# Reworked start of layer A: deeper weight prefetch through reused early buffers, loads of x tied to the weight stream, and a new schedule for building h

A Trainium2 kernel in Tile, reviewed for correctness before it was run.

## The reference

~~~python
import math, functools
import jax, jax.numpy as jnp
from jax import lax
import numpy as np
D_MODEL = 1024
BATCH = 1
SEQ = 128
DEPTH = 2
DEC_BATCH = 1
DEC_SEQ = 512
PAST_LEN = 128
GRID_W = 64
N_MIXERS = 2
N_A_LAYERS = (DEPTH + 1) // 2
N_B_LAYERS = DEPTH // 2
EXPAND = 2
E_WIDTH = EXPAND * D_MODEL
CHUNK_A = 128
G_A = 8
H_B = 8
D_K = 128
D_V = E_WIDTH // H_B
KW = H_B * D_K
VW = H_B * D_V
CONV_K = 5
CHUNK_B = 64
B_IN_WIDTH = 2 * KW + 2 * VW + 4 * H_B
DEEPNORM_ALPHA = (2.0 * DEPTH) ** 0.25
DEEPNORM_BETA = (8.0 * DEPTH) ** -0.25
LN_EPS = 1e-6
POS_BASE = 10000.0
kernel_name = "hybrid_gmlp_deltanet_diffusion_step"
def layer_norm(x, g, b):
    xf = x.astype(jnp.float32)
    mu = jnp.mean(xf, axis=-1, keepdims=True)
    var = jnp.mean(jnp.square(xf - mu), axis=-1, keepdims=True)
    return ((xf - mu) * lax.rsqrt(var + LN_EPS) * g.astype(jnp.float32) + b.astype(jnp.float32)).astype(x.dtype)
def l2norm(x):
    return x * lax.rsqrt(jnp.sum(jnp.square(x), axis=-1, keepdims=True) + LN_EPS)
def sincos_1d(pos, dim):
    omega = 1.0 / (POS_BASE ** (jnp.arange(dim // 2, dtype=jnp.float32) / (dim // 2)))
    ang = pos.astype(jnp.float32)[:, None] * omega[None, :]
    return jnp.concatenate([jnp.sin(ang), jnp.cos(ang)], axis=-1)
def grid_pos_embed(n_tokens):
    rows = n_tokens // GRID_W
    e_row = sincos_1d(jnp.arange(rows), D_MODEL // 2)
    e_col = sincos_1d(jnp.arange(GRID_W), D_MODEL // 2)
    emb = jnp.concatenate([
        jnp.broadcast_to(e_row[:, None, :], (rows, GRID_W, D_MODEL // 2)),
        jnp.broadcast_to(e_col[None, :, :], (rows, GRID_W, D_MODEL // 2))], axis=-1)
    return emb.reshape(rows * GRID_W, D_MODEL)
def adaln(cond, w, b):
    mod = jax.nn.silu(cond) @ w + b
    return jnp.split(mod[:, None, :], 3, axis=-1)
def chunk_mlp_mixer(h, w_in, v_ln_g, v_ln_b, w_s, b_s, w_out):
    B, N, _ = h.shape
    u, v, z = jnp.split(h @ w_in, 3, axis=-1)
    u = jax.nn.gelu(u)
    v = layer_norm(jax.nn.gelu(v), v_ln_g, v_ln_b)
    nc = N // CHUNK_A
    v = v.reshape(B, nc, CHUNK_A, G_A, E_WIDTH // G_A)
    mixed = jnp.einsum('gpq,bcqgd->bcpgd', w_s, v) + b_s.T[None, None, :, :, None]
    mixed = mixed.reshape(B, N, E_WIDTH)
    return (u * mixed * jax.nn.silu(z)) @ w_out
def short_conv(x, w):
    C = x.shape[-1]
    pad = CONV_K // 2
    return lax.conv_general_dilated(
        x, w[:, None, :].astype(x.dtype), window_strides=(1,), padding=[(pad, pad)],
        dimension_numbers=('NWC', 'WIO', 'NWC'), feature_group_count=C)
def gated_delta_chunked(q, k, v, g, beta, s0):
    B, N, H, _ = q.shape
    nc = N // CHUNK_B
    def to_chunks(t):
        t = t.reshape((B, nc, CHUNK_B) + t.shape[2:])
        return jnp.moveaxis(t, 3, 2)
    qc, kc, vc, gc, bc = (to_chunks(t) for t in (q, k, v, g, beta))
    gcum = jnp.cumsum(gc, axis=-1)
    idx = jnp.arange(CHUNK_B)
    tril_strict = idx[:, None] > idx[None, :]
    tril_incl = idx[:, None] >= idx[None, :]
    diff = gcum[..., :, None] - gcum[..., None, :]
    decay = jnp.exp(jnp.where(tril_incl, diff, -jnp.inf))
    kb = kc * bc[..., None]
    A = jnp.where(tril_strict, jnp.einsum('bnhid,bnhjd->bnhij', kb, kc) * decay, 0.0)
    lhs = A + jnp.eye(CHUNK_B, dtype=A.dtype)
    rhs = jnp.concatenate([vc * bc[..., None], kb * jnp.exp(gcum)[..., None]], axis=-1)
    sol = lax.linalg.triangular_solve(lhs, rhs, left_side=True, lower=True)
    u_c, w_c = sol[..., :D_V], sol[..., D_V:]
    qk = jnp.where(tril_incl, jnp.einsum('bnhid,bnhjd->bnhij', qc, kc) * decay, 0.0)
    q_dec = qc * jnp.exp(gcum)[..., None]
    k_dec = kc * jnp.exp(gcum[..., -1:] - gcum)[..., None]
    g_last = jnp.exp(gcum[..., -1])
    def step(S, xs):
        qk_i, qd_i, kd_i, u_i, w_i, gl_i = xs
        v_new = u_i - jnp.einsum('bhcd,bhde->bhce', w_i, S)
        o = jnp.einsum('bhcd,bhde->bhce', qd_i, S) + jnp.einsum('bhij,bhje->bhie', qk_i, v_new)
        S = S * gl_i[..., None, None] + jnp.einsum('bhcd,bhce->bhde', kd_i, v_new)
        return S, o
    xs = tuple(jnp.moveaxis(t, 1, 0) for t in (qk, q_dec, k_dec, u_c, w_c, g_last))
    s_fin, o = lax.scan(step, s0, xs)
    o = jnp.moveaxis(jnp.moveaxis(o, 0, 1), 3, 2).reshape(B, N, H, D_V)
    return o, s_fin
def delta_mixer(h, s0_f, s0_b, w_in, conv_w, A_log, dt_bias, norm_g, w_out):
    B, N, _ = h.shape
    proj = h @ w_in
    qkv, z, ab = jnp.split(proj, [2 * KW + VW, 2 * KW + 2 * VW], axis=-1)
    qkv = jax.nn.silu(short_conv(qkv, conv_w)).astype(jnp.float32)
    q, k, v = jnp.split(qkv, [KW, 2 * KW], axis=-1)
    q = l2norm(q.reshape(B, N, H_B, D_K)) * (D_K ** -0.5)
    k = l2norm(k.reshape(B, N, H_B, D_K))
    v = v.reshape(B, N, H_B, D_V)
    ab = ab.astype(jnp.float32).reshape(B, N, 2, 2, H_B)
    g = -jnp.exp(A_log.astype(jnp.float32)) * jax.nn.softplus(ab[:, :, 0] + dt_bias.astype(jnp.float32))
    beta = jax.nn.sigmoid(ab[:, :, 1])
    o_f, s_f = gated_delta_chunked(q, k, v, g[:, :, 0], beta[:, :, 0], s0_f.astype(jnp.float32))
    flip = lambda t: jnp.flip(t, axis=1)
    o_b, s_b = gated_delta_chunked(flip(q), flip(k), flip(v), flip(g[:, :, 1]), flip(beta[:, :, 1]),
                                   s0_b.astype(jnp.float32))
    o = o_f + flip(o_b)
    o = o * lax.rsqrt(jnp.mean(jnp.square(o), axis=-1, keepdims=True) + LN_EPS) * norm_g.astype(jnp.float32)
    y = o.reshape(B, N, VW).astype(h.dtype) * jax.nn.silu(z)
    return y @ w_out, s_f.astype(h.dtype), s_b.astype(h.dtype)
def run_trunk(x, cond, init_states, w_ada, b_ada, ln_g, ln_b,
              a_w_in, a_ln_g, a_ln_b, a_w_s, a_b_s, a_w_out,
              b_w_in, b_conv_w, b_A_log, b_dt_bias, b_norm_g, b_w_out):
    finals = []
    for i in range(DEPTH):
        shift, scale, gate = adaln(cond, w_ada[i], b_ada[i])
        h = x * (1.0 + scale) + shift
        j = i // N_MIXERS
        if i % N_MIXERS == 0:
            y = chunk_mlp_mixer(h, a_w_in[j], a_ln_g[j], a_ln_b[j], a_w_s[j], a_b_s[j], a_w_out[j])
        else:
            y, s_f, s_b = delta_mixer(h, init_states[:, j, 0], init_states[:, j, 1], b_w_in[j], b_conv_w[j],
                                      b_A_log[j], b_dt_bias[j], b_norm_g[j], b_w_out[j])
            finals.append(jnp.stack([s_f, s_b], axis=1))
        x = layer_norm(DEEPNORM_ALPHA * x + gate * y, ln_g[i], ln_b[i])
    return x, jnp.stack(finals, axis=1)
def setup_inputs(seed: int = 0) -> dict:
    key = jax.random.key(seed)
    ks = jax.random.split(key, 24)
    nrm = lambda k, shape, s: jax.random.normal(k, shape, jnp.float32) * s
    dt = jnp.exp(jax.random.uniform(ks[20], (N_B_LAYERS, 2, H_B), jnp.float32,
                                    math.log(1e-3), math.log(1e-1)))
    return {
        "x_prompt": nrm(ks[0], (BATCH, SEQ, D_MODEL), 1.0),
        "x_sample": nrm(ks[1], (DEC_BATCH, DEC_SEQ, D_MODEL), 1.0),
        "state_delta": nrm(ks[2], (DEC_BATCH, N_B_LAYERS, 2, H_B, D_K, D_V), 0.1),
        "c": nrm(ks[3], (DEC_BATCH, D_MODEL), 1.0),
        "c_ctx": nrm(ks[4], (D_MODEL,), 1.0),
        "w_ada": nrm(ks[5], (DEPTH, D_MODEL, 3 * D_MODEL), D_MODEL ** -0.5),
        "b_ada": nrm(ks[6], (DEPTH, 3 * D_MODEL), 0.02),
        "ln_g": 1.0 + nrm(ks[7], (DEPTH, D_MODEL), 0.02),
        "ln_b": nrm(ks[8], (DEPTH, D_MODEL), 0.02),
        "a_w_in": nrm(ks[9], (N_A_LAYERS, D_MODEL, 3 * E_WIDTH), D_MODEL ** -0.5),
        "a_ln_g": 1.0 + nrm(ks[10], (N_A_LAYERS, E_WIDTH), 0.02),
        "a_ln_b": nrm(ks[11], (N_A_LAYERS, E_WIDTH), 0.02),
        "a_w_s": nrm(ks[12], (N_A_LAYERS, G_A, CHUNK_A, CHUNK_A), CHUNK_A ** -0.5),
        "a_b_s": 1.0 + nrm(ks[13], (N_A_LAYERS, G_A, CHUNK_A), 0.02),
        "a_w_out": nrm(ks[14], (N_A_LAYERS, E_WIDTH, D_MODEL), DEEPNORM_BETA * E_WIDTH ** -0.5),
        "b_w_in": nrm(ks[15], (N_B_LAYERS, D_MODEL, B_IN_WIDTH), D_MODEL ** -0.5),
        "b_conv_w": nrm(ks[16], (N_B_LAYERS, CONV_K, 2 * KW + VW), CONV_K ** -0.5),
        "b_A_log": jnp.log(jax.random.uniform(ks[17], (N_B_LAYERS, 2, H_B), jnp.float32, 1.0, 16.0)),
        "b_dt_bias": dt + jnp.log(-jnp.expm1(-dt)),
        "b_norm_g": 1.0 + nrm(ks[18], (N_B_LAYERS, D_V), 0.02),
        "b_w_out": nrm(ks[19], (N_B_LAYERS, VW, D_MODEL), DEEPNORM_BETA * VW ** -0.5),
    }
def reference(x_prompt, x_sample, state_delta, c, c_ctx, w_ada, b_ada, ln_g, ln_b,
              a_w_in, a_ln_g, a_ln_b, a_w_s, a_b_s, a_w_out,
              b_w_in, b_conv_w, b_A_log, b_dt_bias, b_norm_g, b_w_out):
    trunk = functools.partial(run_trunk, w_ada=w_ada, b_ada=b_ada, ln_g=ln_g, ln_b=ln_b,
                              a_w_in=a_w_in, a_ln_g=a_ln_g, a_ln_b=a_ln_b, a_w_s=a_w_s, a_b_s=a_b_s,
                              a_w_out=a_w_out, b_w_in=b_w_in, b_conv_w=b_conv_w, b_A_log=b_A_log,
                              b_dt_bias=b_dt_bias, b_norm_g=b_norm_g, b_w_out=b_w_out)
    zero_states = jnp.zeros((x_prompt.shape[0], N_B_LAYERS, 2, H_B, D_K, D_V), x_prompt.dtype)
    y_prompt, new_state_delta = trunk(x_prompt, c_ctx[None, :], zero_states)
    x_lat = x_sample + grid_pos_embed(x_sample.shape[1]).astype(x_sample.dtype)[None]
    y_sample, _ = trunk(x_lat, c, state_delta)
    return (y_prompt, y_sample, new_state_delta)
_first_inputs = setup_inputs
def setup_inputs(seed=0):
    import zlib
    import numpy as np
    out = dict(_first_inputs(seed))
    spreads = {}
    factors = {'state_delta': 4.034, 'a_ln_g': 8.0, 'a_ln_b': 8.0, 'a_b_s': 8.0, 'b_norm_g': 8.0}
    for name, (base, spread) in spreads.items():
        noise = np.random.default_rng([zlib.crc32(name.encode()), seed]).standard_normal(out[name].shape)
        drawn = base * np.exp(spread * noise) if base else spread * noise
        out[name] = __import__('jax').numpy.asarray(drawn.astype(out[name].dtype))
    for name, factor in factors.items():
        out[name] = (out[name] * factor).astype(out[name].dtype)
    return out
_narrow_inputs = setup_inputs
def setup_inputs(seed=0):
    out = dict(_narrow_inputs(seed))
    wider = {'a_ln_g': 3.7, 'a_ln_b': 3.45, 'a_b_s': 3.52, 'b_norm_g': 4.04}
    for name, times in wider.items():
        mean = out[name].mean()
        out[name] = (mean + times * (out[name] - mean)).astype(out[name].dtype)
    return out
_drawn_inputs = setup_inputs
def setup_inputs(seed=0):
    import zlib
    import numpy as np
    out = dict(_drawn_inputs(seed))
    spreads = {}
    factors = {}
    for name, (base, spread) in spreads.items():
        noise = np.random.default_rng([zlib.crc32(name.encode()), seed]).standard_normal(out[name].shape)
        drawn = base * np.exp(spread * noise) if base else spread * noise
        out[name] = __import__('jax').numpy.asarray(drawn.astype(out[name].dtype))
    for name, factor in factors.items():
        out[name] = (out[name] * factor).astype(out[name].dtype)
    return out
~~~

## The kernel before

This version passed the check below.

Parts that the change does not touch are left out, as marked.

~~~python
import contextlib
import concourse.bass as bass
import concourse.tile as tile
from concourse import mybir
F32 = mybir.dt.float32
F32R = mybir.dt.float32r
F16 = mybir.dt.float16
AF = mybir.ActivationFunctionType
ALU = mybir.AluOpType
PSUM = bass.MemoryType.PSUM
P = 128
D = 1024
E = 2048
KC = D // P
EC = E // P
NPR = 128
NSA = 512
NT = NPR + NSA
TT = NT // P
HALF = NT // 2
H = 8
DV = 256
CONV = 5
PADN = NT + 2
LN_EPS = 1e-6
ALPHA = (2.0 * 2) ** 0.25
GA = 0.7978845608028654
GB = 0.044715
LV = 7
COUNT = {"pp": 2, "pt": 3, "px": 1, "ps": 2}
WHERE = ("pp", "pp", "pt", "pt", "pt"), ("px", "ps", "ps", "pp", "pp", "pt")
RAWS = 3
HIS = 2
RESW = 3
OSB, OYB = 2, 8
NORMSPLIT = 640
MANUAL = {mybir.EngineType.PE, mybir.EngineType.SP}
OB = 8
AB, A16B, TUB, YB, NB, GB_ = (1, 1), (1, 2), (1, 2), (1, 2), (1, 1), (2, 4)
GROUPS = (0,), (1, 4), (2, 3)
KVB = 4
SCAN = (0.0, 1.0)
STEPS = ((0, 0), (0, 1)), ((1, 0), (4, 1)), ((2, 0), (3, 1)), ((3, 0), (2, 1)), ((4, 0), (1, 1))
RB, SB = 4, 4
NORM_LEN = 1.0
CONV_AT, CONV_LEN, POST_AT, POST_LEN, NORM_AT, GATE_AT, GATE_STEP = 1.0, 1.0, 2.0, 1.0, 0.4, 1.5, 0.6
CAT, CLEN = 0.0, 0.9
CSTEP = CLEN / 40 * 4
EARLY = 2
TAIL, LEFT = 6, 768
TAILA, LOA = 6, (0, 1)
VLO = 0, 1, 2
FLAG = 2
NFIRST, AHEAD0, XAHEAD, GSQ = 9, 10, 4, 3
HAT = 0, 2
VACT = 0, 2
GATES = (-1.9, -1.75)
GE = (-1.75, -1.3), (-1.3, -0.6)
GRB = 6
KLEN = 1.5
CFIRST = 0, .9
GWHO = 0, 2, 0, 1
NSPLIT = 4
SPLIT_AT = (1, 2)
def f32(ap):
    return ap.bitcast(F32)
def tok(c):
    s = 0 if c == 0 else 2 + c * P
    return slice(s, s + P)
ZW, ZPOS = (1, 2, 3, 4, 5, 6, 6, 6), 0
START = 2, 0.3, 1
PIECES = {"scan": 24, "chunk": 40, "norm_o": 4, "gate_z": 4, "conv": 8, "post_k": 13,
          "post_q": 7, "post_v": 5, "gates": 7, "gates_e": 26, "residual": 16}
def stages():
    n = 6
    parts = []
    for w in range(-2, H + 1):
        at = lambda d: 0 <= w + d < H
        add = lambda f, arg, t0, t1, k=None: parts.append((f, arg, k or PIECES[f], w + t0, w + t1))
        slots = [("head", w + 2, q) for q in range(4) if at(2)]
        slots[ZPOS:ZPOS] = [("z", h, q) for h in range(H) if ZW[h] == w for q in (4, 5)]
        start = START[w + 2] if w + 2 < len(START) else 0
        wide = (n - start) / len(slots) if slots else 0
        for i, (kind, h, q) in enumerate(slots):
            i = start + i * wide
# ... lines 86 to 95 left out
        if 0 <= w - RESW < 4:
            add("residual", (w - RESW,), 0, 1)
        if at(0):
            add("scan", (w,), *SCAN)
        if at(1):
            for i, cs in enumerate(GROUPS):
                c0, c1 = CFIRST if w < 0 else (CAT, CAT + CLEN)
                step = (c1 - c0) / CLEN * CSTEP
                add("chunk", (w + 1, cs), c0 + i * step, c1 + i * step)
        if at(-1):
            add("norm_o", (w - 1,), NORM_AT / n, (NORM_AT + NORM_LEN) / n)
            for j in range(2):
                add("gate_z", (w - 1, 4 + j), (GATE_AT + GATE_STEP * j) / n, (GATE_AT + 0.5 + GATE_STEP * j) / n)
    return parts
def turns(parts):
    return sorted((f + (k + 0.5) / n * (t - f), i) for i, (_, _, n, f, t) in enumerate(parts)
                  for k in range(n))
class Stream:
    def __init__(self, k, pool, raws, his, lo_engines):
        self.k, self.pool, self.raws, self.his = k, pool, raws, his
        self.lo_engines = lo_engines
        self.items, self.raw, self.parts, self.size, self.at = [], [], [], [], 0
        self.first, self.ahead, self.late = [], raws, {}
        self.split_ahead = his
        self.lo_at = {}
    def add(self, ap, split=True):
        self.items.append((ap, split))
    def load_to(self, last):
        k, nc = self.k, self.k.nc
        while len(self.raw) < min(last, len(self.items)):
            ap, split = self.items[len(self.raw)]
            size = 1
            for d in ap.shape[1:]:
                size *= d
            if len(self.raw) < len(self.first):
                w = self.first[len(self.raw)]
            else:
                w = k.t(self.pool, [P, D], F32, "wraw", bufs=self.raws)
            dst = w[:, 0:size]
            if len(ap.shape) == 3:
                dst = dst.rearrange("p (a b) -> p a b", a=ap.shape[1])
            nc.sync.dma_start(dst, ap)
            self.raw.append(w)
            self.size.append(size)
            self.parts.append(None)
    def split_to(self, last):
        for i in range(max(0, self.at - 1), min(last, len(self.raw))):
            if self.items[i][1] and self.parts[i] is None:
                for _ in self.pieces(i, 1):
                    pass
    def pieces(self, i, n):
        if i >= len(self.raw) or not self.items[i][1] or self.parts[i] is not None:
            return
        k = self.k
        if i in self.late:
            hl = self.late[i]()
        else:
            hl = [k.t(self.pool, [P, D], F32R, x, bufs=self.his) for x in ("whi", "wlo")]
        self.parts[i] = hl
        eng = self.lo_at.get(i) or self.lo_engines[i % len(self.lo_engines)]
        m = self.size[i] // n
        for j in range(n):
            sl = slice(j * m, (j + 1) * m)
            k.split(hl[0][:, sl], hl[1][:, sl], self.raw[i][:, sl], eng)
            yield
    def take(self, n=1, lazy=False):
        self.load_to(self.at + self.ahead)
        self.split_to(self.at + (n if lazy else self.split_ahead))
        out = [self.parts[i] or self.raw[i] for i in range(self.at, self.at + n)]
        self.at += n
        return out[0] if n == 1 else out
class Places:
    def __init__(self, **kw):
        self.__dict__.update(kw)
class Trunk:
    def __init__(self, tc, a, o):
        self.tc, self.nc, self.a, self.o = tc, tc.nc, a, o
        self.n = 0
    def name(self, s):
        self.n += 1
        return f"{s}_{self.n}"
    def t(self, pool, shape, dt, tag, bufs=None):
        kw = {} if bufs is None else {"bufs": bufs}
        return pool.tile(shape, dt, tag=tag, name=self.name(tag), **kw)
    def pool(self, name, bufs=1, **kw):
        return self.tc.tile_pool(name=name, bufs=bufs, reuse_waits="tile", **kw)
    def dram(self, shape, name):
        return self.tc.dram_tile(shape, F32, name=self.name(name))
    def split(self, hi, lo, src, e_lo=None):
        self.nc.scalar.copy(hi, src)
        (e_lo or self.nc.vector).tensor_tensor(lo, src, f32(hi), op=ALU.subtract)
    def mm3(self, out, l_hi, l_lo, r_hi, r_lo, start, stop):
        mm = self.nc.tensor.matmul
# ... lines 189 to 195 left out
        ve = self.t(sp, [P, n], F32, f"ve{n}")
        nc.vector.tensor_scalar(ve, var, eps, None, op0=ALU.add)
        r = self.t(sp, [P, n], F32, f"rs{n}")
        nc.gpsimd.tensor_tensor(r, ve, self.mhalf[:, 0:n], op=ALU.pow)
        return r
    def gelu2(self, sp, dst, u, n):
        nc = self.nc
        sq = self.t(sp, [P, 512], F32, "gsq", bufs=GSQ)[:, 0:n]
        nc.scalar.activation(sq, u, AF.Square)
        nc.gpsimd.tensor_scalar(sq, sq, GB, 1.0, op0=ALU.mult, op1=ALU.add)
        nc.vector.tensor_tensor(sq, u, sq, op=ALU.mult)
        nc.scalar.activation(sq, sq, AF.Tanh, scale=GA)
        nc.vector.scalar_tensor_tensor(dst, sq, 1.0, u, op0=ALU.add, op1=ALU.mult)
    def constants(self, cp, keep):
        nc, a, t = self.nc, self.a, self.t
        load = nc.sync.dma_start
        self.cT = t(cp, [P, KC, 2], F32, "cT")
        load(self.cT, a["cT"])
        self.ws.load_to(2)
        self.sel2 = t(cp, [P, 2], F32, "sel2")
        load(self.sel2, a["sel2"])
        b_adaT = t(cp, [P, 2, KC, 2], F32, "badaT")
        load(b_adaT, a["b_adaT"])
        self.posr = self.spare[:, 0:32].rearrange("p (a b) -> p a b", a=4)
        load(self.posr, a["posr"])
        self.posc = self.spare[:, 32:288].rearrange("p (a b) -> p a b", a=4)
        load(self.posc, a["posc"])
        self.sil = t(cp, [P, KC, 32], F32, "sil")
        nc.vector.memset(self.sil, 0.0)
        th = t(cp, [P, KC, 2], F32, "silth")
        nc.scalar.activation(th, self.cT, AF.Tanh, scale=0.5)
        nc.vector.tensor_scalar(th, th, 0.5, 0.5, op0=ALU.mult, op1=ALU.add)
        nc.vector.tensor_tensor(self.sil[:, :, 0:2], th, self.cT, op=ALU.mult)
        self.b_ada1 = t(cp, [P, 2, KC, 2], F32, "bada1")
        nc.vector.tensor_copy(self.b_ada1[:, :, :, 0], b_adaT[:, :, :, 0])
        nc.vector.tensor_scalar(self.b_ada1[:, :, :, 1], b_adaT[:, :, :, 1], 1.0, None, op0=ALU.add)
        self.mhalf = t(keep, [P, 8], F32, "mhalf")
        nc.vector.memset(self.mhalf, -0.5)
        self.st = t(keep, [P, 2, KC, 2, 2], F32, "st")
    def late_constants(self, cp):
        nc, a, t = self.nc, self.a, self.t
        self.ident = t(cp, [P, P], F32, "ident")
        nc.sync.dma_start(self.ident, a["ident"])
        self.gate_d = [self.dram([2, D], "gate") for _ in range(2)]
        self.n1 = [self.dram([P, D], "n1") for _ in range(TT)]
        self.x1 = [self.dram([P, D], "x1") for _ in range(TT)]
    def mod_block(self, sp, pp):
        nc, t = self.nc, self.t
        ps = t(pp, [P, 512], F32, "pmod")
        wa = self.ws.take(2)
        for i in range(2):
            w = wa[i].rearrange("p (k n) -> p k n", k=4)
# ... lines 248 to 252 left out
        return m
    def mod_shift_scale(self, sp, pp, layer, kc):
        nc = self.nc
        m = self.mod_block(sp, pp)
        yield
        pt = self.t(pp, [P, 512], F32, "pmod")
        for s in range(2):
            nc.tensor.matmul(pt[:, 2 * s : 2 * s + 2], m[:, s * P : (s + 1) * P], self.sel2, start=True, stop=True)
        for s in range(2):
            nc.vector.tensor_scalar(self.st[:, layer, kc, s, :], pt[:, 2 * s : 2 * s + 2],
                                    self.b_ada1[:, layer, kc, s : s + 1], None, op0=ALU.add)
    def mod_gate(self, sp, pp, layer, blk):
        nc, t = self.nc, self.t
        m = self.mod_block(sp, pp)
        yield
        pg = t(pp, [P, 512], F32, "pmod")
        nc.tensor.matmul(pg[0:2, 0:256], self.sel2, m, start=True, stop=True)
        g = t(sp, [2, 256], F32, "grow")
        cols = slice(blk * 256, (blk + 1) * 256)
        b = t(sp, [2, 256], F32, "gb")
        nc.sync.dma_start(b, self.a["b_adag"][layer : layer + 1, cols].broadcast_to([2, 256]))
        nc.vector.tensor_tensor(g, pg[0:2, 0:256], b, op=ALU.add)
        nc.sync.dma_start(self.gate_d[layer][:, cols], g)
    def make_h(self, sp, pp, kc):
        nc, t = self.nc, self.t
        while len(self.xs) < min(KC, kc + XAHEAD):
            self.xs.append(self.xall[:, len(self.xs) * NT : (len(self.xs) + 1) * NT])
            nc.sync.dma_start(self.xs[-1], self.a["xT"][len(self.xs) - 1])
        x = self.xs[kc]
        yield from self.mod_shift_scale(sp, pp, 0, kc)
        st = self.st[:, 0, kc]
        xs = x[:, NPR:NT].rearrange("p (r c) -> p r c", r=8)
        if kc < 4:
            pos = self.posr[:, kc, :, None].broadcast_to([P, 8, 64])
        else:
            pos = self.posc[:, kc - 4, None, :].broadcast_to([P, 8, 64])
        nc.vector.tensor_tensor(xs, xs, pos, op=ALU.add)
        for c, sl in ((0, slice(0, NPR)), (1, slice(NPR, NT))):
            nc.vector.tensor_scalar(x[:, sl], x[:, sl], st[:, 1, c : c + 1], st[:, 0, c : c + 1],
                                    op0=ALU.mult, op1=ALU.add)
        self.split(self.hT_hi[:, kc, :], self.hT_lo[:, kc, :], x)
    def layer_a(self, py):
        tc, nc, a, t, pool = self.tc, self.nc, self.a, self.t, self.pool
        with pool("a_v") as pv, pool("a_c") as pc:
            early = t(pv, [P, TT, E], F32, "vh").rearrange("p a b -> p (a b)")
            self.xall = early[:, 0 : KC * NT]
            self.ws.first += [early[:, KC * NT + i * D : KC * NT + (i + 1) * D] for i in range(5)]
            wsT = t(pc, [P, 8, P], F32, "wsT")
            bmap = t(pc, [P, EC, P], F32, "bmap")
            glnT = t(pc, [P, EC], F32, "glnT")
            stats = t(pc, [P, TT, 4, 6], F32, "stats")
            with (pool("a_pv", 6, space=PSUM) as ppv, pool("a_pm", 2, space=PSUM) as ppm,
                  pool("a_r") as pr_, pool("a_sv", 3) as ps_):
                lbT = t(pr_, [P, EC], F32, "lbT")
                bs = t(pr_, [P, 8, P], F32, "bs")
                ones = t(pr_, [P, P], F32, "ones")
                self.xs = []
                for blk in range(4):
                    pt = [t(ppv, [P, 512], F32, "pacc") for _ in range(TT)]
                    for kc in range(KC):
                        if (blk, kc) == (0, 0):
                            for _ in self.make_h(ps_, ppm, 0):
                                pass
                        if kc % 2 == 0:
                            w_hi, w_lo = (w.rearrange("p (k n) -> p k n", k=2) for w in self.ws.take())
                        coming = self.make_h(ps_, ppm, kc + 1) if blk == 0 and kc + 1 < KC else iter(())
                        for i in range(TT):
                            if i in HAT:
                                next(coming, None)
                            sl = slice(i * P, (i + 1) * P)
                            self.mm3(pt[i], self.hT_hi[:, kc, sl], self.hT_lo[:, kc, sl],
                                     w_hi[:, kc % 2, :], w_lo[:, kc % 2, :], kc == 0, kc == KC - 1)
                    if blk == 0:
                        vh = t(pv, [P, TT, E], F32, "vh")
                        self.ws.ahead = self.ws.raws
                        nc.sync.dma_start(wsT, a["wsT"])
                        nc.sync.dma_start(glnT, a["a_gT"])
                        nc.sync.dma_start(lbT, a["a_bT"])
                        nc.sync.dma_start(bs, a["a_bs"].rearrange("o (g n) -> o g n", g=8).broadcast_to([P, 8, P]))
                        nc.vector.tensor_scalar(lbT, lbT, 0.25, None, op0=ALU.mult)
                        nc.vector.tensor_scalar(bs, bs, 0.25, None, op0=ALU.mult)
                        nc.vector.memset(ones, 1.0)
                        nc.vector.tensor_scalar(glnT, glnT, 0.25, None, op0=ALU.mult)
                        self.late_constants(self.cp)
                    for i in range(TT):
                        dst = vh[:, i, blk * 512 : (blk + 1) * 512]
                        self.gelu2(ps_, dst, pt[i], 512)
                        nc.vector.bn_stats(stats[:, i, blk, :], dst)
                    if blk == 3:
                        for i in range(TT):
                            mv = t(ps_, [P, 2], F32, "mv")
                            nc.vector.bn_aggr(mv, stats[:, i])
                            r = self.rstd(ps_, mv[:, 1:2], 4.0 * LN_EPS)
                            if i in VACT:
                                nc.scalar.activation(vh[:, i, :], vh[:, i, :], AF.Identity, scale=r,
                                                     bias=self.shift(ps_, mv[:, 0:1], r))
                            else:
                                nc.vector.tensor_scalar(vh[:, i, :], vh[:, i, :], mv[:, 0:1], r,
                                                        op0=ALU.subtract, op1=ALU.mult)
                    if blk == 1:
                        for n in range(2):
                            pr = t(ppm, [P, 512], F32, "pmod")
                            nc.tensor.matmul(pr, ones, wsT[:, 4 * n : 4 * n + 4, :], start=True, stop=True)
                            rs = pr.rearrange("p (g n) -> p g n", g=4)
                            for j in range(8):
                                c = 8 * n + j
                                nc.vector.scalar_tensor_tensor(bmap[:, c, :], rs[:, j // 2, :], lbT[:, c : c + 1],
                                                               bs[:, c // 2, :], op0=ALU.mult, op1=ALU.add)
                y = t(py, [P, EC, NT], F32, "y")
                adas = [(0, KC + b) for b in range(4)] + [(1, b) for b in range(KC + 4)]
                acc = lambda: t(ppv, [P, 512], F32, "pacc")
                for c in range(EC):
                    pu = []
                    for s in range(2):
                        w_hi, w_lo = (w.rearrange("p (k n) -> p k n", k=KC) for w in self.ws.take())
                        for n in range(2):
                            p = acc()
                            for kc in range(KC):
                                sl = slice(n * HALF, (n + 1) * HALF)
                                self.mm3(p[:, 0:HALF], w_hi[:, kc, :], w_lo[:, kc, :],
                                         self.hT_hi[:, kc, sl], self.hT_lo[:, kc, sl], kc == 0, kc == KC - 1)
                            pu.append(p[:, 0:HALF])
                    layer, blk = adas[c]
                    mod = (self.mod_shift_scale(ps_, ppm, layer, blk) if blk < KC
                           else self.mod_gate(ps_, ppm, layer, blk - KC))
                    next(mod)
                    g2 = t(ps_, [P, NT], F32, "xT")
                    th = t(ps_, [P, NT], F32, "thz", bufs=2)
                    for n in range(2):
                        sl = slice(n * HALF, (n + 1) * HALF)
                        self.gelu2(ps_, g2[:, sl], pu[n], HALF)
                        z = pu[2 + n]
                        nc.scalar.activation(th[:, sl], z, AF.Tanh, scale=0.5)
                        nc.vector.scalar_tensor_tensor(th[:, sl], th[:, sl], 1.0, z, op0=ALU.add, op1=ALU.mult)
                    nc.gpsimd.tensor_tensor(g2, g2, th, op=ALU.mult)
                    mx = t(ps_, [P, NT], F32, "mx", bufs=1)
                    for i0, n in ((0, 3), (3, 2)):
                        px = acc()
# ... lines 391 to 397 left out
                    nc.vector.tensor_tensor(y[:, c, :], mx, g2, op=ALU.mult)
                    next(mod, None)
        return y
    def out_phase(self, layer, o):
# ... lines 402 to 405 left out
        for hf in range(2):
            for c in range(2):
                nc.sync.dma_start(gates[hf][:, c, :], self.gate_d[layer][c : c + 1, hf * 512 : (hf + 1) * 512]
                                  .broadcast_to([P, 512]))
        early = []
        for hf in range(2):
            if layer:
                self.ws.lo_engines = [nc.vector]
            pt = [[(slice(512 // n * j, 512 // n * (j + 1)), o.acc(hf, i + j)) for j in range(n)]
                  for i in range(TT) for n in (1 + hf * (i == TT - 1),)]
            def mms(i, kc, ys, w, part):
                sl = slice(i * P, (i + 1) * P)
                for cols, p in part:
                    self.mm3(p[:, 0 : cols.stop - cols.start], ys[0][:, sl], ys[1][:, sl],
                             w[0][:, kc % 2, cols], w[1][:, kc % 2, cols], kc == 0, kc == EC - 1)
            def done(i, cols, p):
                n = cols.stop - cols.start
                at = hf * 512 + cols.start
                res = rt[i][:, at : at + n]
                tmp = t(o.ps, [P, 512], F32, "otmp", bufs=2)[:, 0:n]
                nc.vector.tensor_tensor(tmp, p[:, 0:n], gates[hf][:, min(i, 1), cols], op=ALU.mult)
                eng = nc.vector if hf else nc.gpsimd
                eng.tensor_tensor(res, res, tmp, op=ALU.add)
                if hf:
                    count(i, at, n)
            def count(i, at, n):
                for k in range(at, at + n, 256):
                    nc.vector.bn_stats(stats[:, i, k // 256, :], rt[i][:, k : k + 256])
            tail = 0 if hf == 0 else o.tail
            for kc in range(EC - tail):
                if kc % 2 == 0:
                    w = [x.rearrange("p (k n) -> p k n", k=2) for x in self.ws.take()]
                if hf == 1 and kc == EC - tail - 2 and tail > 4:
                    self.ws.ahead, self.ws.split_ahead = tail // 2 + 1, tail // 2
                ys = early.pop(0) if early else o.get(hf, kc)
                for i in range(TT):
                    mms(i, kc, ys, w, pt[i])
                if hf == 1 and 2 <= kc < 2 + TT:
                    count(kc - 2, 0, 512)
                if hf == 0 and kc < TT:
                    self.load_residual(o, layer, kc, rt[kc])
            if tail:
                w2 = [[x[:, 0:D].rearrange("p (k n) -> p k n", k=2) for x in self.ws.take()] for _ in range(tail // 2)]
                yy = [o.get(hf, kc) for kc in range(EC - tail, EC)]
            if hf == 0:
                self.ws.load_to(self.ws.at + self.ws.ahead)
                self.ws.split_to(self.ws.at + self.ws.split_ahead)
                early = [o.get(1, kc) for kc in range(EARLY)]
            ends = []
            for i in range(TT):
# ... lines 456 to 459 left out
                if hf == 1:
                    mv = t(o.ps, [P, 2], F32, "omv", bufs=2)
                    nc.vector.bn_aggr(mv, stats[:, i])
                    r = self.rstd(o.ps, mv[:, 1:2], LN_EPS)
                    ends.append(o.finish(i, rt[i], mv[:, 0:1], r))
                    next(ends[i], None)
                    if i >= o.lag:
                        next(ends[i - o.lag], None)
            for end in ends:
                next(end, None)
    def shift(self, sp, mean, r):
        nm = self.t(sp, [P, 1], F32, "onm", bufs=2)
# ... lines 472 to 489 left out
    def out_a(self, y):
        nc, a, t = self.nc, self.a, self.t
        lnT = t(self.ca, [P, 2, KC], F32, "lnT")
        nc.sync.dma_start(lnT, a["lnT"])
        gs = t(self.ca, [P, KC, 2], F32, "gs")
# ... lines 495 to 499 left out
        with (self.pool("o_pa", 6, space=PSUM) as ppa, self.pool("o_pt", 2, space=PSUM) as pp,
# ... lines 501 to 506 left out
            o.acc = lambda hf, i: t(ppa, [P, 512], F32, "pacc")
            def get(hf, kc):
                hi, lo = (t(py, [P, NT], F32R, x) for x in ("yhi", "ylo"))
                self.split(hi, lo, y[:, kc, :])
# ... lines 511 to 817 left out
    def chunk(self, h, cs):
# ... lines 819 to 823 left out
        W = 2 * nt * P
# ... lines 825 to 841 left out
        A = t(b1, [P, 2, nt, P], F32, f"A{nt}", bufs=AB[nt - 1])
# ... lines 843 to 846 left out
        M = t(b1, [P, nt, 4, P], F32, f"M{nt}")
# ... lines 848 to 901 left out
        U = U16[:, 0:W].rearrange("p (s t n) -> p s t n", s=2, t=nt)
# ... lines 903 to 914 left out
        T = t(b1, [P, 2, nt, P], F16, f"T16{nt}", bufs=NB[nt - 1])
# ... lines 916 to 933 left out
        G = t(b1, [P, nt, 4, P], F32, f"G{nt}", bufs=GB_[nt - 1])
# ... lines 935 to 943 left out
    def scan(self, h):
# ... lines 945 to 952 left out
        def state(d):
            s = t(b1, [P, DV], F32, "S", bufs=SB)
            nc.sync.dma_start(s, a["state"][d, h])
            return s
        def load(c):
            v = t(b1, [P, DV], F32, "v", bufs=KVB)
            nc.sync.dma_start(v, self.kv_d[h][:, c, P : P + DV])
            return v
        seen = [0] * TT
        def unit(c, d, v):
            S = nxt[d] if c else None
            G = ch[c]
# ... lines 965 to 1012 left out
        for step in STEPS:
            units = []
            for c, d in step:
                kv = load(c) if c else prompt or load(c)
                if c == 0:
                    prompt = kv
                units.append(unit(c, d, kv))
            yield from together(*units)
    def norm_o(self, h):
        nc, t = self.nc, self.t
# ... lines 1023 to 1037 left out
    def project_z(self, h, q):
        nc = self.nc
        if h == H - 2:
            z2 = self.t(self.b1, [P, NT + 6], F32, f"xp{q - 4}")[:, 0:NT]
        else:
            z2 = self.t(self.b1, [P, NT], F32, "z2", bufs=2)
        self.zz[h, q] = z2
        def evac(n, ps):
            dst = z2[:, n * HALF : (n + 1) * HALF]
            nc.scalar.activation(dst, ps[:, 0:HALF], AF.Tanh, scale=0.5)
            nc.vector.scalar_tensor_tensor(dst, dst, 1.0, ps[:, 0:HALF], op0=ALU.add, op1=ALU.mult)
        yield from self.project(evac)
    def gate_z(self, h, q):
        nc, t = self.nc, self.t
        z2, o = self.zz[h, q], self.oo[h]
        j = q - 4
        for c0 in (1, 0):
            p = self.flip(lambda c: o[c][:, j * P : (j + 1) * P], c0)
            yield
            sl = slice(c0 * P, (c0 + p.shape[1]) * P)
            nc.vector.scalar_tensor_tensor(z2[:, sl], p.rearrange("p c n -> p (c n)"), self.ngT[:, j : j + 1],
                                           z2[:, sl], op0=ALU.mult, op1=ALU.mult)
        nc.sync.dma_start(self.y_d[2 * h + j], z2)
        yield
    def out_b(self):
        nc, a, t = self.nc, self.a, self.t
        with self.pool("ob_c") as pc:
            o = Places(pc=pc, ps=pc, tail=TAIL, lag=0)
            o.gate = [(pool, [P, 2, 512], F32, x) for pool, x in ((pc, "gate0"), (self.b1, "M2"))]
            high = lambda: t(self.b1, [P, 2 * NT], F32R, "kq", bufs=3)
            low = lambda n: t(self.b1, [P, n], F32R, "G2", bufs=GB_[1])
            place = lambda: [high(), low(D)]
            for i in range(1, TAIL // 2 - 1):
                self.ws.late[len(self.ws.items) - i] = place
            ln1 = self.ln_rows(pc, 1, "ln1")
            pair, resident = [None], []
            def acc(hf, i):
                return self.bank(WHERE[hf][i], [P, 512])
            def get(hf, kc):
                if kc >= KC and hf == 1:
                    return [x[:, kc - KC, :] for x in resident]
                if kc == KC:
                    resident[:] = [t(self.ph, [P, KC, NT], F32R, x) for x in ("hThi", "hTlo")]
                if kc < KC and kc % 2 == 0:
                    pair[:] = [high()]
                if kc < KC:
                    hi, lo = pair[0][:, kc % 2 * NT : (kc % 2 + 1) * NT], low(NT)
                else:
                    hi, lo = (x[:, kc - KC, :] for x in resident)
                y = t(self.b2, [P, PADN], F32, "cacc")[:, 0:NT]
                nc.sync.dma_start(y, self.y_d[kc])
                self.split(hi, lo, y)
                return hi, lo
            def finish(i, n, mean, r):
                dst = self.o["y_prompt"] if i == 0 else self.o["y_sample"][(i - 1) * P : i * P, :]
                left, right = slice(0, LEFT), slice(LEFT, D)
                x = n[:, left]
                nc.vector.scalar_tensor_tensor(x, x, mean, ln1[:, 0, left], op0=ALU.subtract, op1=ALU.mult)
                nc.vector.scalar_tensor_tensor(x, x, r, ln1[:, 1, left], op0=ALU.mult, op1=ALU.add)
                nc.sync.dma_start(dst[:, left], x)
                nm = self.shift(pc, mean, r)
                x = n[:, right]
                nc.scalar.activation(x, x, AF.Identity, scale=r, bias=nm)
                nc.gpsimd.tensor_tensor(x, x, ln1[:, 0, right], op=ALU.mult)
                nc.gpsimd.tensor_tensor(x, x, ln1[:, 1, right], op=ALU.add)
                nc.sync.dma_start(dst[:, right], x)
                yield
            o.acc, o.get, o.finish = acc, get, finish
            self.out_phase(1, o)
    def stream(self):
        s, a = self.ws, self.a
        def ada(layer, blk):
            for i in range(2):
                s.add(a["w_ada"][layer, blk, i], split=False)
        for kc in range(KC):
            ada(0, kc)
            if kc % 2 == 0:
                s.add(a["w_v"][0, :, kc : kc + 2, :])
        for blk in range(1, 4):
            for kc in range(0, KC, 2):
                s.add(a["w_v"][blk, :, kc : kc + 2, :])
        adas = [(0, KC + b) for b in range(4)] + [(1, b) for b in range(KC + 4)]
        for c in range(EC):
# ... lines 1121 to 1123 left out
        for hf in range(2):
            for kc in range(0, EC, 2):
                s.add(a["a_wo"][hf, :, kc : kc + 2, :])
        for f, arg, *_ in sorted(stages(), key=lambda p: p[3] + 0.5 / p[2] * (p[4] - p[3])):
            if f.startswith("project_"):
                s.add(a["w_b"][arg])
            elif f == "gates":
                s.add(a["w_ab"])
        for hf in range(2):
            for kc in range(0, EC, 2):
                s.add(a["b_wo"][hf, :, kc : kc + 2, :])
    def run(self):
        nc, t, pool = self.nc, self.t, self.pool
        with pool("const") as self.cp, pool("w") as pw, pool("hT") as self.ph:
            self.hT_hi = t(self.ph, [P, KC, NT], F32R, "hThi")
            self.hT_lo = t(self.ph, [P, KC, NT], F32R, "hTlo")
            with pool("a_y") as py, pool("a_k") as self.ca:
                self.ws = Stream(self, pw, RAWS, HIS, [nc.vector, nc.vector, nc.gpsimd])
                self.stream()
                first = t(py, [P, EC, NT], F32, "y").rearrange("p a b -> p (a b)")
                self.ws.first = [first[:, i * D : (i + 1) * D] for i in range(NFIRST)]
                self.ws.ahead = AHEAD0
                self.spare = first[:, NFIRST * D : (NFIRST + 1) * D]
                self.constants(self.ca, self.cp)
                y = self.layer_a(py)
                self.out_a(y)
            self.layer_b()
def trunk(tc, a, o):
    Trunk(tc, a, o).run()
def sincos(pos, dim):
    import numpy as np
    n = np.float32
    omega = n(1.0) / (n(10000.0) ** (np.arange(dim // 2, dtype=n) / n(dim // 2)))
    ang = pos.astype(n)[:, None] * omega.astype(n)[None, :]
    return np.concatenate([np.sin(ang), np.cos(ang)], axis=-1).astype(n)
def layout(i):
    import numpy as np
    c_ = np.ascontiguousarray
    a = {}
    x = np.concatenate([i["x_prompt"][0], i["x_sample"][0]], axis=0)
    a["x"] = c_(x)
    a["xT"] = c_(x.T.reshape(KC, P, NT))
    er, ec = sincos(np.arange(8), 512), sincos(np.arange(64), 512)
    a["posr"] = c_(er.T.reshape(4, P, 8).transpose(1, 0, 2))
    a["posc"] = c_(ec.T.reshape(4, P, 64).transpose(1, 0, 2))
    a["pos"] = c_(np.concatenate([np.repeat(er, 64, axis=0), np.tile(ec, (8, 1))], axis=1))
    cc = np.stack([i["c_ctx"], i["c"][0]], axis=0)
    a["cT"] = c_(cc.T.reshape(KC, P, 2).transpose(1, 0, 2))
    r = np.arange(P)
    a["sel2"] = c_((r[:, None] % 32 == np.arange(2)[None, :]).astype(np.float32))
# ... lines 1174 to 1206 left out
    a["masks"] = c_(np.stack([p > f, p < f, p <= f, p >= f], axis=1).astype(np.float32))
    odd = lambda x, b: x // b % 2
    join = lambda b, m, n: ((m == n) * 1 - ((m // (2 * b) == n // (2 * b)) & (odd(m, b) != odd(n, b)))).astype(np.float16)
    m = join(1, p, f)
    a["wm0"] = c_(np.stack([np.where(p >= f, m, 0), np.where(p <= f, m, 0)], axis=1).astype(np.float16))
    wm = []
    for l in range(1, LV):
        cols = np.argsort(odd(r, 1 << l), kind="stable")
        m = join(1 << l, p, f)[:, cols].reshape(P, 2, 1, 64)
        wm.append(np.concatenate([m, m], axis=2))
    a["wm"] = c_(np.stack(wm, axis=1))
    return a
_OUTS = [("y_prompt", (NPR, D)), ("y_sample", (NSA, D)), ("new_state", (2, H, P, DV))]
def kernel(**inputs):
    import numpy as np
    import concourse.bacc as bacc
    from concourse.bass_utils import run_bass_kernel_spmd
    nc = bacc.Bacc("TRN2", target_bir_lowering=False, num_devices=1)
    arrays, a, o = {}, {}, {}
    for name, v in layout({k: np.asarray(v) for k, v in inputs.items()}).items():
        arrays[f"in_{name}"] = v
        a[name] = nc.dram_tensor(f"in_{name}", v.shape, mybir.dt.from_np(v.dtype), kind="ExternalInput").ap()
    for name, shape in _OUTS:
        o[name] = nc.dram_tensor(f"out_{name}", shape, F32, kind="ExternalOutput").ap()
    with tile.TileContext(nc) as tc:
        trunk(tc, a, o)
    r = run_bass_kernel_spmd(nc, [arrays], core_ids=[0]).results[0]
    return (r["out_y_prompt"].reshape(1, NPR, D), r["out_y_sample"].reshape(1, NSA, D),
            r["out_new_state"].reshape(1, 1, 2, H, P, DV))
~~~

## The change

The start of the kernel should keep the DMA queue full. Fourteen weight pieces are loaded at once into memory that `y` and `vh` do not need yet. Nine of those places are then used twice more, so that all 32 pieces up to the last value block avoid the three-slot `wraw` ring.
The loads of x are hooked into the weight stream, and the first value block's four weight pieces are split at chosen points instead of inside `take`. Each h block is built one step ahead of its matmuls. ScalarE writes the high part directly, and VectorE computes h and the low remainder.

~~~diff
--- before.py
+++ after.py
@@ -50,10 +50,9 @@
 TAIL, LEFT = 6, 768
 TAILA, LOA = 6, (0, 1)
 VLO = 0, 1, 2
 FLAG = 2
-NFIRST, AHEAD0, XAHEAD, GSQ = 9, 10, 4, 3
-HAT = 0, 2
+NFIRST, NEARLY, GSQ = 9, 5, 3
 VACT = 0, 2
 GATES = (-1.9, -1.75)
 GE = (-1.75, -1.3), (-1.3, -0.6)
 GRB = 6
@@ -117,14 +116,20 @@
         self.items, self.raw, self.parts, self.size, self.at = [], [], [], [], 0
         self.first, self.ahead, self.late = [], raws, {}
         self.split_ahead = his
         self.lo_at = {}
+        self.before, self.own, self.user = {}, set(), {}
     def add(self, ap, split=True):
         self.items.append((ap, split))
     def load_to(self, last):
         k, nc = self.k, self.k.nc
-        while len(self.raw) < min(last, len(self.items)):
+        last = min(last, len(self.items), max(len(self.first), self.at + self.raws))
+        while len(self.raw) < last:
+            if self.user.get(len(self.raw), -1) >= self.at:
+                break
             ap, split = self.items[len(self.raw)]
+            if len(self.raw) in self.before:
+                self.before[len(self.raw)]()
             size = 1
             for d in ap.shape[1:]:
                 size *= d
             if len(self.raw) < len(self.first):
@@ -139,9 +144,9 @@
             self.size.append(size)
             self.parts.append(None)
     def split_to(self, last):
         for i in range(max(0, self.at - 1), min(last, len(self.raw))):
-            if self.items[i][1] and self.parts[i] is None:
+            if self.items[i][1] and self.parts[i] is None and i not in self.own:
                 for _ in self.pieces(i, 1):
                     pass
     def pieces(self, i, n):
         if i >= len(self.raw) or not self.items[i][1] or self.parts[i] is not None:
@@ -158,8 +163,10 @@
             sl = slice(j * m, (j + 1) * m)
             k.split(hl[0][:, sl], hl[1][:, sl], self.raw[i][:, sl], eng)
             yield
     def take(self, n=1, lazy=False):
+        while self.at in self.own:
+            self.at += 1
         self.load_to(self.at + self.ahead)
         self.split_to(self.at + (n if lazy else self.split_ahead))
         out = [self.parts[i] or self.raw[i] for i in range(self.at, self.at + n)]
         self.at += n
@@ -207,20 +214,20 @@
         nc.scalar.activation(sq, sq, AF.Tanh, scale=GA)
         nc.vector.scalar_tensor_tensor(dst, sq, 1.0, u, op0=ALU.add, op1=ALU.mult)
     def constants(self, cp, keep):
         nc, a, t = self.nc, self.a, self.t
-        load = nc.sync.dma_start
+        load = nc.scalar.dma_start
         self.cT = t(cp, [P, KC, 2], F32, "cT")
-        load(self.cT, a["cT"])
-        self.ws.load_to(2)
+        nc.sync.dma_start(self.cT, a["cT"])
         self.sel2 = t(cp, [P, 2], F32, "sel2")
         load(self.sel2, a["sel2"])
         b_adaT = t(cp, [P, 2, KC, 2], F32, "badaT")
         load(b_adaT, a["b_adaT"])
         self.posr = self.spare[:, 0:32].rearrange("p (a b) -> p a b", a=4)
         load(self.posr, a["posr"])
+        self.ws.load_to(self.ws.ahead)
         self.posc = self.spare[:, 32:288].rearrange("p (a b) -> p a b", a=4)
-        load(self.posc, a["posc"])
+        nc.sync.dma_start(self.posc, a["posc"])
         self.sil = t(cp, [P, KC, 32], F32, "sil")
         nc.vector.memset(self.sil, 0.0)
         th = t(cp, [P, KC, 2], F32, "silth")
         nc.scalar.activation(th, self.cT, AF.Tanh, scale=0.5)
@@ -272,32 +279,44 @@
         b = t(sp, [2, 256], F32, "gb")
         nc.sync.dma_start(b, self.a["b_adag"][layer : layer + 1, cols].broadcast_to([2, 256]))
         nc.vector.tensor_tensor(g, pg[0:2, 0:256], b, op=ALU.add)
         nc.sync.dma_start(self.gate_d[layer][:, cols], g)
+    def load_x(self, kc):
+        self.nc.sync.dma_start(self.xall[:, kc * NT : (kc + 1) * NT], self.a["xT"][kc])
     def make_h(self, sp, pp, kc):
         nc, t = self.nc, self.t
-        while len(self.xs) < min(KC, kc + XAHEAD):
-            self.xs.append(self.xall[:, len(self.xs) * NT : (len(self.xs) + 1) * NT])
-            nc.sync.dma_start(self.xs[-1], self.a["xT"][len(self.xs) - 1])
-        x = self.xs[kc]
-        yield from self.mod_shift_scale(sp, pp, 0, kc)
-        st = self.st[:, 0, kc]
+        x = self.xall[:, kc * NT : (kc + 1) * NT]
         xs = x[:, NPR:NT].rearrange("p (r c) -> p r c", r=8)
         if kc < 4:
             pos = self.posr[:, kc, :, None].broadcast_to([P, 8, 64])
         else:
             pos = self.posc[:, kc - 4, None, :].broadcast_to([P, 8, 64])
         nc.vector.tensor_tensor(xs, xs, pos, op=ALU.add)
-        for c, sl in ((0, slice(0, NPR)), (1, slice(NPR, NT))):
-            nc.vector.tensor_scalar(x[:, sl], x[:, sl], st[:, 1, c : c + 1], st[:, 0, c : c + 1],
-                                    op0=ALU.mult, op1=ALU.add)
-        self.split(self.hT_hi[:, kc, :], self.hT_lo[:, kc, :], x)
+        yield from self.mod_shift_scale(sp, pp, 0, kc)
+        st = self.st[:, 0, kc]
+        hi, lo = self.hT_hi[:, kc, :], self.hT_lo[:, kc, :]
+        for c, sl in ((1, slice(NPR, NT)), (0, slice(0, NPR))):
+            scale, bias = st[:, 1, c : c + 1], st[:, 0, c : c + 1]
+            nc.scalar.activation(hi[:, sl], x[:, sl], AF.Identity, scale=scale, bias=bias)
+            h = t(sp, [P, NT], F32, "xT")[:, sl]
+            nc.vector.tensor_scalar(h, x[:, sl], scale, bias, op0=ALU.mult, op1=ALU.add)
+            nc.vector.tensor_tensor(lo[:, sl], h, f32(hi[:, sl]), op=ALU.subtract)
     def layer_a(self, py):
         tc, nc, a, t, pool = self.tc, self.nc, self.a, self.t, self.pool
         with pool("a_v") as pv, pool("a_c") as pc:
             early = t(pv, [P, TT, E], F32, "vh").rearrange("p a b -> p (a b)")
             self.xall = early[:, 0 : KC * NT]
-            self.ws.first += [early[:, KC * NT + i * D : KC * NT + (i + 1) * D] for i in range(5)]
+            ws, fresh = self.ws, self.ws.first
+            ws.first = fresh + [early[:, KC * NT + i * D : KC * NT + (i + 1) * D] for i in range(NEARLY)] + 2 * fresh
+            ws.user = {i: i - (NFIRST + NEARLY if i < 2 * NFIRST + NEARLY else NFIRST)
+                       for i in range(NFIRST + NEARLY, len(ws.first))}
+            ws.ahead = NFIRST + NEARLY
+            for kc in range(KC):
+                ws.before[2 * kc + 2 + (kc + 1) // 2] = lambda kc=kc: self.load_x(kc)
+            wv = [2, 7, 12, 17]
+            ws.own.update(wv)
+            ws.lo_at.update((i, nc.vector) for i in wv)
+            self.constants(self.ca, self.cp)
             wsT = t(pc, [P, 8, P], F32, "wsT")
             bmap = t(pc, [P, EC, P], F32, "bmap")
             glnT = t(pc, [P, EC], F32, "glnT")
             stats = t(pc, [P, TT, 4, 6], F32, "stats")
@@ -305,27 +324,34 @@
                   pool("a_r") as pr_, pool("a_sv", 3) as ps_):
                 lbT = t(pr_, [P, EC], F32, "lbT")
                 bs = t(pr_, [P, 8, P], F32, "bs")
                 ones = t(pr_, [P, P], F32, "ones")
-                self.xs = []
+                hs = [self.make_h(ps_, ppm, kc) for kc in range(KC)]
+                turn = {(0, 0): 1, (0, 1): 1}
+                for kc in range(2, KC):
+                    turn[kc - 2, TT - 1] = turn[kc - 1, 1] = kc
                 for blk in range(4):
                     pt = [t(ppv, [P, 512], F32, "pacc") for _ in range(TT)]
                     for kc in range(KC):
                         if (blk, kc) == (0, 0):
-                            for _ in self.make_h(ps_, ppm, 0):
-                                pass
+                            next(hs[0])
+                            list(ws.pieces(wv[0], 2))
+                            next(hs[0], None)
                         if kc % 2 == 0:
-                            w_hi, w_lo = (w.rearrange("p (k n) -> p k n", k=2) for w in self.ws.take())
-                        coming = self.make_h(ps_, ppm, kc + 1) if blk == 0 and kc + 1 < KC else iter(())
+                            w = ws.parts[wv[kc // 2]] if blk == 0 else ws.take()
+                            w_hi, w_lo = (x.rearrange("p (k n) -> p k n", k=2) for x in w)
                         for i in range(TT):
-                            if i in HAT:
-                                next(coming, None)
+                            if blk == 0 and i == 2 and kc % 2 and kc < KC - 1:
+                                list(ws.pieces(wv[(kc + 1) // 2], 2))
+                            if blk == 0 and (kc, i) in turn:
+                                next(hs[turn[kc, i]], None)
                             sl = slice(i * P, (i + 1) * P)
                             self.mm3(pt[i], self.hT_hi[:, kc, sl], self.hT_lo[:, kc, sl],
                                      w_hi[:, kc % 2, :], w_lo[:, kc % 2, :], kc == 0, kc == KC - 1)
                     if blk == 0:
                         vh = t(pv, [P, TT, E], F32, "vh")
-                        self.ws.ahead = self.ws.raws
+                        ws.ahead = NFIRST
+                        ws.load_to(ws.at + ws.ahead)
                         nc.sync.dma_start(wsT, a["wsT"])
                         nc.sync.dma_start(glnT, a["a_gT"])
                         nc.sync.dma_start(lbT, a["a_bT"])
                         nc.sync.dma_start(bs, a["a_bs"].rearrange("o (g n) -> o g n", g=8).broadcast_to([P, 8, P]))
@@ -357,8 +383,9 @@
                             for j in range(8):
                                 c = 8 * n + j
                                 nc.vector.scalar_tensor_tensor(bmap[:, c, :], rs[:, j // 2, :], lbT[:, c : c + 1],
                                                                bs[:, c // 2, :], op0=ALU.mult, op1=ALU.add)
+                ws.ahead = ws.raws
                 y = t(py, [P, EC, NT], F32, "y")
                 adas = [(0, KC + b) for b in range(4)] + [(1, b) for b in range(KC + 4)]
                 acc = lambda: t(ppv, [P, 512], F32, "pacc")
                 for c in range(EC):
@@ -1141,11 +1168,9 @@
                 self.ws = Stream(self, pw, RAWS, HIS, [nc.vector, nc.vector, nc.gpsimd])
                 self.stream()
                 first = t(py, [P, EC, NT], F32, "y").rearrange("p a b -> p (a b)")
                 self.ws.first = [first[:, i * D : (i + 1) * D] for i in range(NFIRST)]
-                self.ws.ahead = AHEAD0
                 self.spare = first[:, NFIRST * D : (NFIRST + 1) * D]
-                self.constants(self.ca, self.cp)
                 y = self.layer_a(py)
                 self.out_a(y)
             self.layer_b()
 def trunk(tc, a, o):
~~~

## The check

The check is the build for the chip, then a run in the instruction-level simulator with its race detector on. The run must end, and the outputs must be finite and agree with the reference within bounds. The ways it can end:

A. it passes
B. a data race: two accesses to the same memory (SBUF, PSUM or DRAM) that nothing orders, a PSUM bank conflict among them
C. a semaphore race: a wait that different increments can meet, or an increment or clear that is not ordered with a wait and can change what the wait sees
D. deadlock or hang: instructions wait on each other for ever, whether the build finds the cycle, the simulator stops, or the run times out
E. NaN or inf turns up in an output or on the way
F. wrong values: finite, but they differ from the reference by more than the check allows
G. a read of memory that was never written or still holds another tile's data, or an access out of bounds
H. the build refuses the kernel: no space, an operand or instruction that the hardware rules do not allow, or a check of the builder such as low-precision accumulation
I. the chip stops the program with an error

## The review, before the run

**Stream indices.** `stream()` puts the modulation weights at 0,1 / 3,4 / 5,6 / 8,9 / 10,11 / 13,14 / 15,16 / 18,19. The block-0 value weights are at 2, 7, 12, 17, which is `wv`. Blocks 1–3 hold 20–31. `ws.first` has 9+5+18 = 32 entries, so `wraw` starts at item 32, and no item of layer A's later loop lands in `first`. No `take(2)` straddles an owned index.

**Reused places (greatest risk).** Items 14–22 reuse the places of 0–8, and items 23–31 those of 14–22. `user` says exactly this (i−14, then i−9). The guard `self.user.get(len(self.raw), -1) >= self.at` proves only that `at` has passed the earlier item. For an owned item, `while self.at in self.own` can pass it before it is split, so the order in the code must save it:
- Item 16 overwrites item 2. It is loaded in `hs[1]`'s take (at 2→3), after `list(ws.pieces(wv[0], 2))`.
- Item 21 overwrites item 7. It is loaded in `hs[3]`'s take at (1,4), after the split at (1,2).
- Item 12 is in `early`, which is not reused before `vh`. It is split at (3,2).
- Item 26 overwrites item 17. It is loaded in `hs[7]`'s take at (5,4), after the split at (5,2).

All four are in the right order. The other items are read by the modulation matmuls or split before `at` passes them. Reads and overwrites share one tile, so the framework orders the DMA behind them.

**Does each take find its items?** Loaded counts after the takes of hs[0..7] are 14, 17, 19, 22, 23, 23, 24, 27, then 29 at the end of block 0. Each count covers the items taken. In blocks 1–3 the takes at 21, 22 and 23 raise it to 30, 31 and 32. At 30 and 31 the cap `self.at + self.raws` admits items 32 and 33, inside three slots.

**Loads of x.** The hooks fall before items 2, 5, 7, 10, 12, 15, 17, 20. Blocks 0–4 are loaded in `constants`, and 5, 6, 7 in the takes of hs[1], hs[2], hs[3], well before their use. `self.xall` and `ws.ahead` are set before `constants` runs.

**Generators.** `make_h` yields once, and each `hs[k]` gets two `next` calls. `turn` has no colliding keys. `hs[k]` finishes at (k−1, 1), before the matmuls of kc = k. The next one starts only afterwards, so two `pmod` banks suffice.

**Slots.** `whi`/`wlo` (two each) go to 2, 7, 12, 17, 20, 21. Item 12 is split after the matmuls of kc 0–1, item 17 after kc 2–3, and items 20 and 21 after block 0. `xT` was already a [P, NT] tag with three slots in that pool, so space is unchanged. `early` has its last reader before `vh` is written. `first` has its last reader, the split of item 31, in the take at 30, before the new `y`.

**Numerics.** The Trainium skill's "ScalarE: Activation LUTs" gives the affine one fused rounding, while VectorE computes its own h. Since `lo` is h minus the stored `hi`, any difference in `hi` is absorbed. Column 1 goes with NPR:NT and column 0 with the prompt, as before. The position is still added first. Both slices of `hi` and `lo` are written.

**The new cap later on.** In `out_phase` the tail sets ahead to 4 and split_ahead to 3. The cap loads at most three ahead, and the splits stop at three in both versions. The same items are split at the same takes; at most one load per take moves to the next take. The last three items of `b_wo` are all loaded.

**Other.** Constants on the scalar queue are ordinary copies into disjoint bytes with tracked readers. Outer pools already took tiles inside inner ones, as `late_constants` shows.

Least trusted: the owned items, where `at` does not prove that a piece was read. Next is the cap's effect on stream users in code not shown.

A 86%, B 3%, C 1%, D 4%, E 1%, F 2%, G 1%, H 2%, I 0%.

Forecast: A.

## The result

The version passed the check. It also gave the right result on a Trainium2 chip.

## An earlier try

An earlier version of this change gave wrong values:

~~~text
output 0 (1, 128, 1024): relative error 8.380e-01 (under 2e-2 is asked for); farthest at (0, 46, 939): -2.758779287338257 for 4.154698848724365
output 1 (1, 512, 1024): relative error 8.588e-01 (under 2e-2 is asked for); farthest at (0, 103, 470): -3.106265068054199 for 4.388891696929932
output 2 (1, 1, 2, 8, 128, 256): relative error 9.877e-01 (under 2e-2 is asked for); farthest at (0, 0, 1, 5, 32, 120): 1.0013105869293213 for 3.367479085922241
~~~

From that version to this one:

~~~diff
--- before.py
+++ after.py
@@ -111,25 +111,27 @@
                   for k in range(n))
 class Stream:
     def __init__(self, k, pool, raws, his, lo_engines):
         self.k, self.pool, self.raws, self.his = k, pool, raws, his
         self.lo_engines = lo_engines
         self.items, self.raw, self.parts, self.size, self.at = [], [], [], [], 0
         self.first, self.ahead, self.late = [], raws, {}
         self.split_ahead = his
         self.lo_at = {}
-        self.before, self.own = {}, set()
+        self.before, self.own, self.user = {}, set(), {}
     def add(self, ap, split=True):
         self.items.append((ap, split))
     def load_to(self, last):
         k, nc = self.k, self.k.nc
         last = min(last, len(self.items), max(len(self.first), self.at + self.raws))
         while len(self.raw) < last:
+            if self.user.get(len(self.raw), -1) >= self.at:
+                break
             ap, split = self.items[len(self.raw)]
             if len(self.raw) in self.before:
                 self.before[len(self.raw)]()
             size = 1
             for d in ap.shape[1:]:
                 size *= d
             if len(self.raw) < len(self.first):
                 w = self.first[len(self.raw)]
             else:
@@ -299,18 +301,20 @@
             nc.vector.tensor_scalar(h, x[:, sl], scale, bias, op0=ALU.mult, op1=ALU.add)
             nc.vector.tensor_tensor(lo[:, sl], h, f32(hi[:, sl]), op=ALU.subtract)
     def layer_a(self, py):
         tc, nc, a, t, pool = self.tc, self.nc, self.a, self.t, self.pool
         with pool("a_v") as pv, pool("a_c") as pc:
             early = t(pv, [P, TT, E], F32, "vh").rearrange("p a b -> p (a b)")
             self.xall = early[:, 0 : KC * NT]
             ws, fresh = self.ws, self.ws.first
             ws.first = fresh + [early[:, KC * NT + i * D : KC * NT + (i + 1) * D] for i in range(NEARLY)] + 2 * fresh
+            ws.user = {i: i - (NFIRST + NEARLY if i < 2 * NFIRST + NEARLY else NFIRST)
+                       for i in range(NFIRST + NEARLY, len(ws.first))}
             ws.ahead = NFIRST + NEARLY
             for kc in range(KC):
                 ws.before[2 * kc + 2 + (kc + 1) // 2] = lambda kc=kc: self.load_x(kc)
             wv = [2, 7, 12, 17]
             ws.own.update(wv)
             ws.lo_at.update((i, nc.vector) for i in wv)
             self.constants(self.ca, self.cp)
             wsT = t(pc, [P, 8, P], F32, "wsT")
             bmap = t(pc, [P, EC, P], F32, "bmap")
~~~

## Which parts matter

Each of these was run through the same check:

- the change without its part at lines 211 to 222 (from `load = nc.sync.dma_start`) of the kernel before: read memory that it had not written, or went out of bounds ("RuntimeError: Attempt to read data for sbuf tensor vh_4_79 (id: 9) accessed memory that's uninitialized")

## Why

**The reuse guard.** `ws.first` has 32 entries. Items 14–22 reuse the places of items 0–8, and items 23–31 reuse the places of items 14–22. Two lines in `load_to` stop an early overwrite: `if self.user.get(len(self.raw), -1) >= self.at:` and `break`.

The earlier try lacked these lines and the `ws.user` table, and it gave finite, wrong values in all three outputs. Its code can be counted out:
- `constants` loads items 0–13.
- The takes of `hs[1]`, `hs[2]` and `hs[3]` start at 3, 5 and 8. With `ahead` 14 they raise the count to 17, 19 and 22. This is still safe, because items 0–7 have had their reads written by then.
- The take of `hs[4]` starts at 10, and `load_to(24)` issues items 22 and 23. Item 23 lands on item 14, which only `hs[5]` takes.
- `hs[5]` at 13 issues 24–26 over 15–17, `hs[6]` at 15 issues 27 and 28 over 18 and 19, and `hs[7]` at 18 issues 29–31 over 20–22.

So each of items 14–22 is replaced before its reader stands in the code. The modulation matmuls and splits that come later read bytes that are properly written and properly ordered, but belong to another weight piece. Dependency tracking follows the order of the code, so it keeps this wrong order faithfully.

With the guard, `hs[4]` stops at 23, because `user[23]` is 14 and `at` is 10. The counts after the last four takes are 23, 23, 24 and 27. The call after block 0 gives 29.

**Owned items.** The guard compares with `at`, and `while self.at in self.own` moves `at` past an owned item whether or not it was split. For these items the order of the code decides:
- Item 2 is split before `hs[1]`'s take issues item 16.
- Item 7 is split at (1, 2), before `hs[3]`'s take at (1, 4) issues item 21.
- Item 17 is split at (5, 2), before `hs[7]`'s take at (5, 4) issues item 26.

Moving the split of item 17 behind (5, 4) would pass the guard, since 17 is below 18, and would split item 26's data instead. That was not run.

**The loads of x.** `load_x` runs only from `self.before[len(self.raw)]()`, and the first hook sits at item 2. `make_h` now adds the position before `yield from self.mod_shift_scale(sp, pp, 0, kc)`, so x must be loaded before that block's own take. `self.ws.load_to(self.ws.ahead)` in `constants` loads items 0–13 and with them x blocks 0–4. The takes of `hs[1]`, `hs[2]` and `hs[3]` bring blocks 5, 6 and 7.

The run without the part from `load = nc.sync.dma_start` confirms this. The old `self.ws.load_to(2)` issues items 0 and 1 only, so no hook fires before `hs[0]` reads x. The message names `vh_4_79`. Counting calls of `name` gives hThi 1, hTlo 2, y 3 and vh 4, so this is the tile `early`, which holds `xall`.

**Numbers.** ScalarE writes `hi` and VectorE computes `h` separately. `lo` is `h` minus the stored `hi`, so a small difference between the two engines' affine results goes into `lo`.

**Not settled.** No run moved a split, a `turn` entry or the cap `max(len(self.first), self.at + self.raws)` alone. The runs also do not show how much each overwritten piece added to the earlier error.

## On a chip

This version also gave the right result on a Trainium2 chip, as stated with the result, so correctness there is shown for that run. A simulator pass alone would leave open the real completion times of DMAs: the Trainium skill's "DMA: Bandwidth & Descriptors" says that two DMAs on one queue are not ordered, so the reused places rely on the generated semaphore waits. Nothing shown says whether the deeper prefetch is faster.

## The review in hindsight

The forecast was right. The deciding step was taking the reused places first, writing out `user` as "i−14, then i−9", and checking the loaded count after every take: "14, 17, 19, 22, 23, 23, 24, 27". The stop at 23 in that row is where the guard first acts, and where the earlier try went on to overwrite item 14.

The review also saw that the guard "proves only that `at` has passed the earlier item" and closed the gap for the owned items from the order of the code. Its check that x blocks 0–4 come from `constants` is the dependence that the run with a part left out exposed.

One sentence is loose: "The other items are read by the modulation matmuls or split before `at` passes them." For modulation items, `take(2)` advances `at` before `mod_block` writes the matmuls. They are safe because no `load_to` stands between that take and those matmuls. The conclusion holds, but the stated reason fits only the split items.

## What to carry to other kernels

When a prefetch reuses places inside a larger tile, write down the loaded count after each take, and check for every overwriting load that the last reader of the old data stands earlier in the code. Dependency tracking orders accesses as they are written, so a load issued too early can give finite wrong values, as in the earlier try. When a load is hooked to another stream's progress, count which hooks have fired before the first read. Prefetching two items instead of fourteen was enough for an uninitialized read here.
